# A change to a kernel

A Trainium2 kernel in Tile. Each change is traced through the code before it is run; then its result is given, and at the end why.

## The inputs

From the reference program:

~~~python
D_MODEL = 1024
BATCH = 1
SEQ = 512
DEPTH = 1
EPS = 1e-6
D_FF = 2816
N_MOD = 9
GLA_HEADS = 4
GLA_DK = D_MODEL // 2
GLA_DV = D_MODEL
GLA_HK = GLA_DK // GLA_HEADS
GLA_HV = GLA_DV // GLA_HEADS
GLA_RANK = 16
GLA_TAU = 16.0
GLA_CHUNK = 64
FOX_HEADS = 16
FOX_HD = D_MODEL // FOX_HEADS
FOX_W = FOX_HEADS * FOX_HD
Q_BLOCK = 128
SPLITS = (GLA_DK, GLA_DK, GLA_DV, GLA_RANK, GLA_DV, FOX_W, FOX_W, FOX_W, FOX_HEADS, D_MODEL, D_MODEL)
IN_COLS = 2 * GLA_DK + 2 * GLA_DV + GLA_RANK + 3 * FOX_W + FOX_HEADS + 2 * D_MODEL
kernel_name = "hybrid_gla_fox_macaron_adaln"
_drawn_inputs = setup_inputs
def setup_inputs(seed: int = 0) -> dict:
    key = jax.random.key(seed)
    ks = jax.random.split(key, 20)
    L, D = DEPTH, D_MODEL
    nrm = jax.random.normal
    def w(k, shape, fan_in):
        return nrm(k, shape, jnp.float32) * fan_in ** -0.5
    return {
        "x": nrm(ks[0], (BATCH, SEQ, D), jnp.float32),
        "c": nrm(ks[1], (BATCH, D), jnp.float32),
        "w_ada": w(ks[2], (L, D, N_MOD * D), D) * 0.5,
        "b_ada": 0.02 * nrm(ks[3], (L, N_MOD * D), jnp.float32),
        "g_pre": 1.0 + 0.05 * nrm(ks[4], (L, 3, D), jnp.float32),
        "g_post": 1.0 + 0.05 * nrm(ks[5], (L, 3, D), jnp.float32),
        "w_gu1": w(ks[6], (L, D, 2 * D_FF), D),
        "w_dn1": w(ks[7], (L, D_FF, D), D_FF),
        "w_gu2": w(ks[8], (L, D, 2 * D_FF), D),
        "w_dn2": w(ks[9], (L, D_FF, D), D_FF),
        "w_in": w(ks[10], (L, D, IN_COLS), D),
        "w_a2": w(ks[11], (L, GLA_RANK, GLA_DK), GLA_RANK),
        "b_a": 0.1 * nrm(ks[12], (L, GLA_DK), jnp.float32),
        "b_f": 1.0 + 0.1 * nrm(ks[13], (L, FOX_HEADS), jnp.float32),
        "g_gla": 1.0 + 0.05 * nrm(ks[14], (L, GLA_DV), jnp.float32),
        "w_pa": w(ks[15], (L, GLA_DV, D), GLA_DV),
        "w_pb": w(ks[16], (L, FOX_W, D), FOX_W),
        "w_out": w(ks[17], (L, D, D), D),
    }
def setup_inputs(seed=0):
    import zlib
    import numpy as np
    out = dict(_drawn_inputs(seed))
    spreads = {}
    factors = {'g_post': 3.108, 'b_a': 4.853, 'b_f': 62.576, 'g_gla': 5.291}
    for name, (base, spread) in spreads.items():
        noise = np.random.default_rng([zlib.crc32(name.encode()), seed]).standard_normal(out[name].shape)
        drawn = base * np.exp(spread * noise) if base else spread * noise
        out[name] = __import__('jax').numpy.asarray(drawn.astype(out[name].dtype))
    for name, factor in factors.items():
        out[name] = (out[name] * factor).astype(out[name].dtype)
    return out
~~~

## The kernel

This version passes the check below. Parts that the changes do not touch are left out, as marked.

~~~python
from contextlib import ExitStack, contextmanager
import concourse.bass as bass
import concourse.tile as tile
from concourse import mybir
from concourse.masks import make_identity
from concourse._compat import with_exitstack
F32 = mybir.dt.float32
F32R = mybir.dt.float32r
U8 = mybir.dt.uint8
BF16 = mybir.dt.bfloat16
AF = mybir.ActivationFunctionType
ALU = mybir.AluOpType
P = 128
T = 512
D = 1024
NT = T // P
KD = D // P
DFF = 2816
KF = DFF // P
EPS = 1e-6
QA, KA, VA, AL, RA, QB, KB, VB, FB, GA, GB = (
    0, 512, 1024, 2048, 2064, 3088, 4112, 5136, 6160, 6176, 7200)
LEVELS = (64, 32, 16, 8, 4, 2, 1)
NEG = -1e30
NU = 69
NTMP = 4
NRAW = 4
NW = 5
NMM = 6
LOOK = 4
SEVEN = (2, 3, 4, 6, 7, 8, 9)
KTAIL = 6
ROWS_A = (4, 5, 5, 4)
@with_exitstack
def tile_hybrid_layer(
    ctx: ExitStack, tc: tile.TileContext,
    x, c, w_ada, b_ada, g_pre, g_post, w_gu1, w_dn1, w_gu2, w_dn2,
    w_in, w_a2, b_a, b_f, g_gla, w_pa, w_pb, w_out, out,
):
    nc = tc.nc
    x, out = x[0], out[0]
    w_ada, b_ada, g_pre, g_post = w_ada[0], b_ada[0], g_pre[0], g_post[0]
    w_in, w_a2, b_a, b_f, g_gla = w_in[0], w_a2[0], b_a[0], b_f[0], g_gla[0]
    w_pa, w_pb, w_out = w_pa[0], w_pb[0], w_out[0]
    sb = ctx.enter_context(tc.tile_pool(name="sb", bufs=1))
    dr = ctx.enter_context(tc.tile_pool(name="dr", bufs=1, space=bass.MemoryType.DRAM))
    pm = ctx.enter_context(tc.tile_pool(name="pm", bufs=NMM, space=bass.MemoryType.PSUM))
    pa = ctx.enter_context(tc.tile_pool(name="pa", bufs=8 - NMM, space=bass.MemoryType.PSUM))
    uid = [0]
    def nm(s):
        uid[0] += 1
        return f"{s}_{uid[0]}"
    def unit(dt=F32, shape=(P, 512)):
        return sb.tile(list(shape), dt, tag="u", bufs=NU, name=nm("u"))
    def tmp(shape=(P, 512), dt=F32):
        return sb.tile(list(shape), dt, tag="t2", bufs=NTMP, name=nm("t2"))
    def junk(n=512):
        return sb.tile([P, n], BF16, tag="jk", bufs=1, name=nm("jk"))
    def acc(shape=(P, 512)):
        return pm.tile(list(shape), F32, tag="mm", name=nm("mm"))
    def aux(shape=(P, 512)):
        return pa.tile(list(shape), F32, tag="aux", name=nm("aux"))
    def small(n, tag="sm", bufs=16):
        return sb.tile([P, n], F32, tag=tag, bufs=bufs, name=nm(tag))
    def after_inst(i, j):
        tc.add_manual_dep(i, j.name, mybir.DependencyInfo(
            mybir.DependencyClass.NoSync, mybir.DependencyReason.DATA), reason="in_order")
    @contextmanager
    def in_order(last):
        start = len(nc.cur_bb.bb.instructions)
        yield
        for i in list(nc.cur_bb.bb.instructions)[start:]:
            if i.engine in last:
                after_inst(i, last[i.engine])
            last[i.engine] = i
    @contextmanager
    def not_before(last):
        start = len(nc.cur_bb.bb.instructions)
        yield
        for i in list(nc.cur_bb.bb.instructions)[start:]:
            if i.engine in last:
                after_inst(i, last[i.engine])
    ident = sb.tile([P, P], F32, tag="ident", name="ident")
    make_identity(nc, ident)
    ones_r = sb.tile([P, P], F32R, tag="ones", name="ones")
    ones = ones_r.bitcast(F32)
    nc.vector.memset(ones, 1.0)
    mhalf = sb.tile([P, 4], F32, tag="mhalf", name="mhalf")
# ... lines 89 to 95 left out
    ]
    xt = [None] * NT
    def load_x(src, pin, between=()):
        for t in range(NT):
            xt[t] = [unit(), unit()]
            for h in range(2):
                i = (nc.scalar if between and h else nc.sync).dma_start(
                    xt[t][h], src[t * P:(t + 1) * P, h * 512:(h + 1) * 512])
                if pin:
                    tc.keep_in_program_order(i)
                if between and not h:
                    nc.sync.dma_start(*between.pop(0))
    load_x(x, False, small_loads)
    xd = dr.tile([T, D], F32, name="xd")
    cols = sb.tile([P, 108], F32, tag="cols", name="cols")
    csil = sb.tile([P, 8], F32, tag="csil", name="csil")
    def small_columns():
        rps = aux((P, P))
        nc.tensor.transpose(rps[:, :108], rows[:108, :], ident[:108, :108])
        nc.vector.tensor_copy(cols, rps[:, :108])
        cth = small(8)
        nc.scalar.activation(cth, cols[:, 96:104], AF.Tanh, scale=0.5)
        nc.vector.scalar_tensor_tensor(csil, cth, 1.0, cols[:, 96:104], ALU.add, ALU.mult)
        nc.vector.tensor_scalar(csil, csil, 0.5, None, ALU.mult)
    def raw_load(src, shape):
        raw = sb.tile([P] + list(shape), F32, tag="raw", bufs=NRAW, name=nm("raw"))
        nc.sync.dma_start(raw, src)
        return raw
    def split_added(raw, shape):
        hi = sb.tile([P] + list(shape), F32R, tag="whi", bufs=NW, name=nm("whi"))
        lo = sb.tile([P] + list(shape), F32R, tag="wlo", bufs=NW, name=nm("wlo"))
        nc.scalar.copy(hi, raw)
        nc.scalar.activation(lo, raw, AF.Copy, scale=-1.0)
        nc.gpsimd.dma_start(lo.bitcast(F32), raw, accum_op=ALU.add)
        return hi, lo
    def split(raw, shape, eng=None):
        hi = sb.tile([P] + list(shape), F32R, tag="whi", bufs=NW, name=nm("whi"))
        lo = sb.tile([P] + list(shape), F32R, tag="wlo", bufs=NW, name=nm("wlo"))
        nc.scalar.copy(hi, raw)
        (eng or nc.vector).tensor_tensor(lo, raw, hi.bitcast(F32), ALU.subtract)
        return hi, lo
    class Block:
        def __init__(self, w, k0, nk, c0, ncol):
            self.args, self.st = (w, k0, nk, c0, ncol), 1024 // ncol
            self.parts, self.raw = [None] * nk, {}
        def spans(self, a, b):
            nk = self.args[2]
            return [(r, min(self.st, nk - r)) for r in range(a, nk if b is None else b, self.st)]
        def fetch(self, a=0, b=None):
            w, k0, nk, c0, ncol = self.args
            for r, n in self.spans(a, b):
                if r not in self.raw:
                    src = w[(k0 + r) * P:(k0 + r + n) * P, c0:c0 + ncol].rearrange("(k p) c -> p k c", p=P)
                    self.raw[r] = raw_load(src, (n, ncol))
        def load(self, a=0, b=None, eng=None):
            self.fetch(a, b)
            for r, n in self.spans(a, b):
                if self.parts[r] is None:
                    hi, lo = split(self.raw[r], (n, self.args[4]), eng)
                    for j in range(n):
                        self.parts[r + j] = (hi[:, j, :], lo[:, j, :])
        def __getitem__(self, k):
            return self.parts[k]
    PARTS = ((0, 0), (0, 1), (1, 0))
    def mm3(ps, a, b, first, last):
        for n, (i, j) in enumerate(PARTS):
            nc.tensor.matmul(ps, a[i], b[j], start=first and n == 0, stop=last and n == 2)
    def cut(pair, cs):
        return pair[0][:, cs], pair[1][:, cs]
    def hilo(hi, lo, src, eng=None):
        nc.scalar.copy(hi, src)
        (eng or nc.vector).tensor_tensor(lo, src, hi.bitcast(F32), ALU.subtract)
    def ada_acc(src):
        a = tmp()
        for kh in range(4):
            raw = sb.tile([P, 2, 512], F32, tag="raw", bufs=NRAW, name=nm("raw"))
            src(raw, kh)
            for j in range(2):
                k = kh * 2 + j
                if k == 0:
                    nc.vector.tensor_scalar(a, raw[:, j, :], csil[:, 0:1], None, ALU.mult)
                else:
                    nc.vector.scalar_tensor_tensor(a, raw[:, j, :], csil[:, k:k + 1], a, ALU.mult, ALU.add)
        return a
    def two_parts(a):
        pair = unit(F32R), unit(F32R)
        hilo(*pair, a)
        return pair
    def ada_fetch_first(ch):
        w2 = w_ada[:, 0:2 * D].rearrange("(k p) (m c) -> p k m c", p=P, m=2)
        us = []
        for k in range(KD):
            u = unit()
            nc.sync.dma_start(u.rearrange("p (m c) -> p m c", m=2), w2[:, k, :, ch * 256:(ch + 1) * 256])
            us.append(u)
        return us
    def ada_sum_a(us, ks):
        for k in ks:
            nc.scalar.activation(us[k], us[k], AF.Copy, scale=csil[:, k:k + 1])
            if k:
                nc.gpsimd.tensor_tensor(us[0], us[0], us[k], ALU.add)
    def ada_sum_b(us, k0):
        a = tmp()
        nc.vector.tensor_scalar(a, us[k0], csil[:, k0:k0 + 1], None, ALU.mult)
        for k in range(k0 + 1, KD):
            nc.vector.scalar_tensor_tensor(a, us[k], csil[:, k:k + 1], a, ALU.mult, ALU.add)
        nc.vector.tensor_tensor(a, a, us[0], ALU.add)
        return a
    def col_pair():
        return (sb.tile([P, KD], F32, tag="shc", bufs=2, name=nm("shc")),
                sb.tile([P, KD], F32, tag="scc", bufs=2, name=nm("scc")))
    def mod_cols(shc, scc, i, ch):
        w2 = w_ada[:, 3 * i * D:(3 * i + 2) * D].rearrange("(k p) (m c) -> p k m c", p=P, m=2)
        def src(raw, kh):
            for m in range(2):
                nc.sync.dma_start(raw[:, :, m * 256:(m + 1) * 256],
                                  w2[:, 2 * kh:2 * kh + 2, m, ch * 256:(ch + 1) * 256])
        a = ada_acc(src)
        def rest():
            mod_turn(shc, scc, i, ch, mod_reduce(a))
        return rest
    def mod_reduce(a):
        ps = aux((P, 4))
        for j in range(4):
            nc.tensor.matmul(ps[:, j:j + 1], a[:, j * P:(j + 1) * P], ones[:, 0:1], start=True, stop=True)
        return ps
    def mod_turn(shc, scc, i, ch, ps):
        js = slice(2 * ch, 2 * ch + 2)
        b0 = 24 * i + 2 * ch
        g0 = 72 + 8 * i + 2 * ch
        nc.vector.scalar_tensor_tensor(scc[:, js], ps[:, 2:4], 1.0, cols[:, b0 + 8:b0 + 10], ALU.add, ALU.add)
        nc.vector.tensor_tensor(shc[:, js], ps[:, 0:2], cols[:, b0:b0 + 2], ALU.add)
        nc.vector.tensor_tensor(scc[:, js], scc[:, js], cols[:, g0:g0 + 2], ALU.mult)
    def mod_gate(g, i, h, factor):
        c0 = (3 * i + 2) * D + h * 512
# ... lines 231 to 235 left out
        def src(raw, kh):
            nc.sync.dma_start(raw, w_ada[kh * 256:(kh + 1) * 256, c0:c0 + 512].rearrange("(k p) c -> p k c", p=P))
# ... lines 238 to 240 left out
        def rest():
            ps = aux()
            nc.tensor.matmul(ps, ones_r, hi, start=True, stop=False)
            nc.tensor.matmul(ps, ones_r, lo, start=False, stop=True)
            nc.vector.scalar_tensor_tensor(gs, ps, factor, gs, ALU.mult, ALU.mult)
        return rest
    def rstd_of(s0, s1, width):
        n = s1.shape[1]
        ms = small(n)
        if s0 is None:
            nc.gpsimd.tensor_scalar(ms, s1, 1.0 / width, EPS, ALU.mult, ALU.add)
        else:
            e0 = small(n)
            nc.gpsimd.tensor_scalar(e0, s0, 1.0, width * EPS, ALU.mult, ALU.add)
            nc.gpsimd.tensor_scalar(ms, s1, e0, 1.0 / width, ALU.add, ALU.mult)
        r = small(n)
        nc.gpsimd.tensor_tensor(r, ms, mhalf[:, 0:n], ALU.pow)
        return r
    def sumsq(src, dst):
        nc.scalar.activation(junk(src.shape[-1]), src, AF.Square, accum_out=dst)
    def h_tiles():
        return [(unit(F32R), unit(F32R)) for _ in range(KD)]
    def x_stat(t):
        ss = small(2)
        for h in range(2):
            sumsq(xt[t][h], ss[:, h:h + 1])
        return rstd_of(ss[:, 0:1], ss[:, 1:2], D)
    def x_norm(t, r):
        xn = []
        for h in range(2):
            xx = tmp()
            nc.vector.tensor_scalar(xx, xt[t][h], r, None, ALU.mult)
            xn.append(xx)
        return xn
    def x_turned(tp, xn, dp, bank=aux):
        ps = bank((P, 2, 256))
        for j in range(2):
            d = 2 * dp + j
            for e in range(2):
                nc.tensor.transpose(ps[:, j, e * P:(e + 1) * P], xn[e][d // 4][:, (d % 4) * P:(d % 4 + 1) * P], ident)
        return ps
    def make_h(tp, hs, shc, scc, keep=None):
        xn = [x_norm(2 * tp + e, x_stat(2 * tp + e)) for e in range(2)]
        ts = slice(tp * 256, (tp + 1) * 256)
        for dp in range(4):
            ps = x_turned(tp, xn, dp)
            ht = (tmp if keep is None else lambda s: unit(F32, s))((P, 2, 256))
            if keep is not None:
                keep[tp, dp] = ht
            for j in range(2):
                d = 2 * dp + j
                nc.vector.tensor_scalar(ht[:, j], ps[:, j], scc[:, d:d + 1], shc[:, d:d + 1], ALU.mult, ALU.add)
                hilo(hs[d][0][:, ts], hs[d][1][:, ts], ht[:, j], nc.gpsimd)
    def post_first(y, g, ss, yg):
        for t in range(NT):
            nc.vector.tensor_tensor(yg[t], y[t], g, ALU.mult)
            sumsq(y[t], ss[t][:, 0:1])
    def post_second(t, y, g, ss, yg):
        y1 = tmp()
        sumsq(y, ss[t][:, 1:2])
        nc.vector.tensor_tensor(y1, y, g, ALU.mult)
        r = rstd_of(ss[t][:, 0:1], ss[t][:, 1:2], D)
        nc.vector.scalar_tensor_tensor(xt[t][0], yg[t], r, xt[t][0], ALU.mult, ALU.add)
        nc.vector.scalar_tensor_tensor(xt[t][1], y1, r, xt[t][1], ALU.mult, ALU.add)
    def gu_blocks(w_gu, jb):
        return Block(w_gu, 0, KD, jb * 256, 256), Block(w_gu, 0, KD, DFF + jb * 256, 256)
    def gu_matmuls(ps, gw, uw, hs, ks, ts, js=range(4), late=False):
        for j in js:
            cs = slice(j // 2 * P, (j // 2 + 1) * P)
            p_, w_ = ps[j // 2][j % 2], (gw, uw)[j % 2]
            for n, (k, i, e) in enumerate([(k, *ie) for k in ks for ie in PARTS] if not late else
                                          [(k, *ie) for ie in ((0, 0), (1, 0), (0, 1)) for k in ks]):
                nc.tensor.matmul(p_[:, ts], w_[k][i][:, cs], hs[k][e][:, ts],
                                 start=ks[0] == 0 and n == 0, stop=ks[-1] == KD - 1 and n == 3 * len(ks) - 1)
    def right_sides(h4):
        n, at = h4
        sums = [[], [], [], []]
        for k in range(0, 4, n):
            b11, b12, b21, b22 = at(0, k), at(1, k), at(0, 4 + k), at(1, 4 + k)
            t3, t1, t2, t4 = b12, unit(F32, (P, n, 256)), b22, b21
            nc.vector.tensor_tensor(t1, b12, b11, ALU.subtract)
            nc.vector.tensor_tensor(t3, b22, b12, ALU.subtract)
            nc.vector.tensor_tensor(t2, b22, t1, ALU.subtract)
            nc.vector.tensor_tensor(t4, b21, t2, ALU.subtract)
            for to, t in zip(sums, (t1, t2, t3, t4)):
                if k % 2 == 0:
                    to.append((unit(F32R, (P, 2, 256)), unit(F32R, (P, 2, 256))))
                hilo(*[part[:, k % 2:k % 2 + n] for part in to[-1]], t)
        return [lambda k, e, s=s: s[k // 2][e][:, k % 2] for s in sums]
    class Seven:
        N = 7
        def __init__(self, wa, wb, hs, rs, turned=False, added=()):
            self.w, self.turned, self.added = (wa, wb), turned, added
            b11, b21, b22 = [lambda k, e, k0=k0, ts=ts: hs[k0 + k][e][:, ts] for k0, ts in
                             ((0, slice(0, 256)), (4, slice(0, 256)), (4, slice(256, 512)))]
            t1, t2, t3, t4 = rs
            self.right, self.left = (b11, t2, t1, t3, b21, t4, b22), []
        def prep(self, n):
            wa, wb = self.w
            if n == 0:
                wa.fetch(0, 4)
                wb.fetch()
                wa.fetch()
                self.a = [wa.raw[0], wa.raw[4], wb.raw[0], wb.raw[4]]
            a11, a12, a21, a22 = self.a
            if n == 1:
                nc.vector.tensor_tensor(a21, a21, a22, ALU.add)
                nc.vector.tensor_tensor(a11, a21, a11, ALU.subtract)
            elif n == 3:
                nc.vector.tensor_tensor(a21, a22, a11, ALU.subtract)
            part = (a11, a11, a21, a21, a12, a22, a12)[n]
            self.left.append((split_added if n in self.added else split)(part, (4, 256)))
            if n == 4:
                nc.vector.tensor_tensor(a12, a12, a11, ALU.subtract)
        def run(self, n):
            if n == 0:
                self.x, self.y, self.z = [acc((P, 2, 256)) for _ in range(3)]
            ps, first = (self.x, self.y, self.z, self.y, self.x, self.y, self.z)[n], n < 3
            left, right = self.left[n], self.right[n]
            for k in range(4):
                for j in range(2):
                    js = slice(j * P, (j + 1) * P)
                    for m, (i, e) in enumerate(PARTS):
                        w_, h_ = left[i][:, k], right(k, e)
                        nc.tensor.matmul(ps[:, j], *((h_[:, js], w_) if self.turned else (w_[:, js], h_)),
                                         start=first and k + j + m == 0, stop=k == 3 and m == 2,
                                         skip_group_check=True)
            if n == 0:
                self.p1 = tmp((P, 2, 256))
                nc.scalar.copy(self.p1, ps)
            elif n == 1:
                self.u2 = self.plus(ps, self.p1)
            elif n == 3:
                self.u3 = self.plus(ps, self.p1)
                self.plus(self.z, self.u3, self.u3)
            elif n == 6:
                self.plus(self.y, self.p1, self.p1)
                self.plus(ps, self.u2, self.u2)
        def plus(self, ps, a, out=None):
            o = tmp((P, 2, 256)) if out is None else out
            nc.vector.tensor_tensor(o, ps, a, ALU.add)
            return o
        def result(self):
            return ((self.x, self.u2), (self.p1, self.u3))
    def seven(w_gu, jb, hs, rs, act):
        s = Seven(*gu_blocks(w_gu, jb), hs, rs)
        for n in range(s.N):
            s.prep(n)
        for n in range(s.N):
            s.run(n)
        gates, ups = s.result()
        a = [(unit(F32R), unit(F32R)) for _ in range(2)]
        for h in range(2):
            th = tmp((P, 2, 256))
            nc.scalar.activation(th, gates[h], AF.Silu)
            nc.vector.tensor_tensor(th, th, ups[h], ALU.mult)
            for j in range(2):
                ts = slice(h * 256, (h + 1) * 256)
                hilo(a[j][0][:, ts], a[j][1][:, ts], th[:, j])
        act.extend(a)
    def ffn(w_gu, w_dn, hs, extra, gate, after, ps=None, by_seven=(), keep=None,
            source=None):
        act = []
        for jb in range(KF // 2):
# ... lines 405 to 409 left out
            if ps is None:
# ... lines 411 to 416 left out
                for ts in (slice(0, 256), slice(256, 512)) if jb == 0 else (slice(0, 512),):
                    for kk in range(0, KD, 4):
                        gu_matmuls(ps, gw, uw, hs, range(kk, kk + 4), ts)
                if late:
                    late()
            for pg, pu in ps:
                th = tmp()
                nc.scalar.activation(th, pg, AF.Silu)
                nc.vector.tensor_tensor(th, th, pu, ALU.mult)
                a = (unit(F32R), unit(F32R))
                hilo(a[0], a[1], th)
                act.append(a)
            ps = None
        down(w_dn, act, gate, after, source, extra)
    def down(w, act, gate, after, source=None, extra=()):
        nk = len(act)
        ss = [small(2, "ss", 4) for _ in range(NT)]
        yg = None
        g = []
        for dh in range(2):
            if dh == 1 and source is not None:
                load_x(source, True)
            ys = [acc() for _ in range(NT)]
            groups = [(k, 2) for k in range(0, nk, 2)]
            if dh == 1:
                groups = groups[:-KTAIL // 2] + [(nk - KTAIL, KTAIL)]
            for k0, n in groups:
                wp = Block(w, k0, n, dh * 512, 512)
                wp.load()
                if dh == 0 and k0 % 4 == 0:
                    rest = gate(g, k0 // 4) if k0 < 8 else extra.pop(0)() if extra else None
                for t in range(NT):
                    ts = slice(t * P, (t + 1) * P)
                    for k in range(n):
                        mm3(ys[t], cut(act[k0 + k], ts), wp[k], k0 + k == 0, k0 + k == nk - 1)
                if dh == 0 and k0 % 4 == 2 and rest:
                    rest()
            if dh == 0:
                yg = [unit() for _ in range(NT)]
                post_first(ys, g[0], ss, yg)
            else:
                for t in range(NT):
                    post_second(t, ys[t], g[1], ss, yg)
                    after(t)
    sh1, sc1 = col_pair()
    hs = h_tiles()
    xT = [unit() for _ in range(KD)]
    for u in xT:
        nc.gpsimd.memset(u[:, 0:1], 0.0)
# ... lines 466 to 468 left out
    with in_order(last):
# ... lines 470 to 477 left out
        def norm(t):
            xx = sb.tile([P, D], F32, tag="wlo", bufs=NW, name=nm("xn"))
            for h in range(2):
                nc.vector.tensor_scalar(xx[:, h * 512:(h + 1) * 512], xt[t][h], rs_[t], None, ALU.mult)
            xn.append([xx[:, 0:512], xx[:, 512:1024]])
        for t in range(NT):
            rs_.append(x_stat(t))
            if t == 1:
                norm(0)
                small_columns()
        def turn(tp, dp, eng):
            ps = x_turned(tp, xn[2 * tp:2 * tp + 2], dp, (aux, acc)[dp % 2])
            for j in range(2):
                eng(xT[2 * dp + j][:, tp * 256:(tp + 1) * 256], ps[:, j])
        def modulated(ch, a, n):
            mod_turn(sh1, sc1, 0, ch, mod_reduce(a))
# ... lines 494 to 499 left out
            for e in range(2):
                d = 2 * ch + e
                hilo(hs[d][0], hs[d][1], ht[e])
            if ch < 3:
                ada_sum_a(ada[ch + 1], range(n, ROWS_A[ch + 1]))
# ... lines 505 to 511 left out
        for dp in range(4):
            turn(1, dp, nc.scalar.copy)
        a = ada_sum_b(ada[0], ROWS_A[0])
        first[0].load(0, 4)
        first[1].load(0, 4, nc.gpsimd)
        modulated(0, a, 3)
        for ch in range(4):
            ks, part = (2 * ch, 2 * ch + 1), 3 if ch < 3 else 4
            gu_matmuls(ps0, *first, hs, ks, slice(0, 512), range(part), True)
            if ch < 3:
                a = ada_sum_b(ada[ch + 1], ROWS_A[ch + 1])
                if ch == 1:
                    first[0].load(4, 8)
                    first[1].load(4, 8, nc.gpsimd)
                modulated(ch + 1, a, (5, 4, 0)[ch])
            gu_matmuls(ps0, *first, hs, ks, slice(0, 512), range(part, 4), True)
    sh2, sc2 = col_pair()
    extra = [lambda ch=ch: mod_cols(sh2, sc2, 1, ch) for ch in range(4)]
    nxt = []
    def after1(t):
        if t == 0:
            nxt.append(h_tiles())
        if t % 2:
            make_h(t // 2, nxt[-1], sh2, sc2)
        for h in range(2):
            nc.sync.dma_start(xd[t * P:(t + 1) * P, h * 512:(h + 1) * 512], xt[t][h])
    with not_before(last):
        ffn(w_gu1[0], w_dn1[0], hs, extra, lambda g, h: mod_gate(g, 0, h, 0.5), after1, ps0, SEVEN,
            (1, lambda tp, k: xT[k][:, tp * 256:(tp + 1) * 256].unsqueeze(1)), x)
    hs = nxt[-1]
    sh3, sc3 = col_pair()
    extra = [lambda ch=ch: mod_cols(sh3, sc3, 2, ch) for ch in range(4)]
    halves = (slice(0, 64), slice(64, P))
    class Fill:
        def __init__(self):
            self.steps, self.at, self.loaded = [], 0, 0
        def add(self, load, run):
            self.steps.append((load, run))
        def run(self, n=None):
            n = len(self.steps) - self.at if n is None else n
            for _ in range(min(n, len(self.steps) - self.at)):
                while self.loaded < min(len(self.steps), self.at + 1 + LOOK):
                    self.steps[self.loaded][0]()
                    self.loaded += 1
                self.steps[self.at][1]()
                self.at += 1
        def mark(self):
            return len(self.steps)
        def until(self, mark):
            self.run(mark - self.at)
        def extra(self, fn):
            late = []
            self.add(lambda: late.append(fn()), lambda: late[0]())
        def nat(self, c0, evac):
            blk = Block(w_in, 0, KD, c0, 512)
            ps = []
            def step(kb, tp):
                if not ps:
                    ps.extend(acc() for _ in range(NT))
                for t in (2 * tp, 2 * tp + 1):
                    for k in (2 * kb, 2 * kb + 1):
                        mm3(ps[t], cut(hs[k], slice(t * P, (t + 1) * P)), blk[k], k == 0, k == KD - 1)
                    if kb == 3:
                        evac(t, ps[t])
            for kb in range(4):
                for tp in range(2):
                    self.add(lambda kb=kb, tp=tp: None if tp else blk.load(2 * kb, 2 * kb + 2),
                             lambda kb=kb, tp=tp: step(kb, tp))
        def tr(self, todo, evac):
            ps = []
            def step(kk, n):
                if not ps:
                    ps.extend(acc() for _ in todo)
                wp, j, src = todo[n]
                src = src()
                for k in range(kk, kk + 4):
                    mm3(ps[n], cut(wp[k], slice(j * P, (j + 1) * P)), src[k], k == 0, k == KD - 1)
                if kk and n == len(todo) - 1:
                    evac(ps)
            for kk in (0, 4):
                for n in range(len(todo)):
                    self.add(lambda kk=kk, n=n: todo[n][0].load(kk, kk + 4), lambda kk=kk, n=n: step(kk, n))
        def qk(self, qc, kc, scale, dst):
            qw, kw = Block(w_in, 0, KD, qc, 256), Block(w_in, 0, KD, kc, 256)
            def evac(ps):
                for e in range(2):
                    q, k = unit(), unit()
                    nc.scalar.activation(q, ps[2 * e], AF.Copy, scale=scale)
                    nc.scalar.copy(k, ps[2 * e + 1])
                    dst.append((q, k))
            self.tr([(w_, e, lambda: hs) for e in range(2) for w_ in (qw, kw)], evac)
        def qk_one(self, qc, kc, scale, dst):
            qw, kw = Block(w_in, 0, KD, qc, P), Block(w_in, 0, KD, kc, P)
            def evac(ps):
                q, k = unit(), unit()
                nc.scalar.activation(q, ps[0], AF.Copy, scale=scale)
                nc.scalar.copy(k, ps[1])
                dst.append((q, k))
            self.tr([(w_, 0, lambda: hs) for w_ in (qw, kw)], evac)
        def qk_parts(self, qc, kc, scale, dst):
            qw, kw = Block(w_in, 0, KD, qc, P), Block(w_in, 0, KD, kc, P)
            def evac(ps):
                late.append(lambda: parts(*ps))
            def parts(q, k):
                qx, ky, kx = [(unit(F32R), unit(F32R)) for _ in range(3)]
                for e in range(2):
                    n, o = halves[e], halves[1 - e]
                    nc.scalar.copy(ky[e][n], k[n])
                    nc.vector.tensor_tensor(kx[e][n], k[n], ky[e][n].bitcast(F32), ALU.subtract)
                    nc.scalar.activation(qx[e][n], q[n], AF.Copy, scale=scale)
                    nc.vector.scalar_tensor_tensor(qx[e][o], q[n], scale, qx[e][n].bitcast(F32),
                                                   ALU.mult, ALU.subtract)
                    nc.vector.tensor_copy(kx[e][o], ky[e][n])
                    nc.scalar.copy(ky[e][o], kx[e][n])
                dst.append((qx, ky, kx))
            self.tr([(w_, 0, lambda: hs) for w_ in (qw, kw)], evac)
    F = Fill()
    late = []
    vb = [[unit(), unit()] for _ in range(NT)]
    for g in range(2):
        F.nat(VB + g * 512, lambda t, ps, g=g: nc.scalar.copy(vb[t][g], ps))
    fqk = []
    F.qk_parts(QB, KB, 0.125, fqk)
    F.until(8)
    rawg = sb.tile([P, KD, P], F32, tag="raw", bufs=NRAW, name="rawg")
    nc.gpsimd.memset(rawg, 0.0)
    nc.sync.dma_start(rawg[:, :, 0:16], w_in[:, AL:AL + 16].rearrange("(k p) c -> p k c", p=P))
    nc.sync.dma_start(rawg[:, :, 32:48], w_in[:, FB:FB + 16].rearrange("(k p) c -> p k c", p=P))
    gw_ = sb.tile([P, KD, P], F32R, tag="whi", bufs=NW, name="gw")
    nc.scalar.copy(gw_, rawg)
    nc.vector.tensor_tensor(gw_[:, :, 64:112], rawg[:, :, 0:48], gw_[:, :, 0:48].bitcast(F32), ALU.subtract)
    gps = acc()
    for k in range(KD):
        for e in range(2):
            nc.tensor.matmul(gps, gw_[:, k], hs[k][e], start=k + e == 0, stop=k + e == KD)
    z, zl = unit(), tmp()
    nc.vector.tensor_copy(zl[0:48], gps[64:112])
    nc.vector.tensor_tensor(z[0:48], gps[0:48], zl[0:48], ALU.add)
    def stacked(parts):
        u = unit(F32R)
        nc.gpsimd.memset(u[0:80].bitcast(F32), 0.0)
        def fill(src):
            i = parts.index(0) * 32
            hi = u[i:i + 16]
            nc.scalar.copy(hi, src)
            for n, e in enumerate(parts):
                if n * 32 != i:
                    o = u[n * 32:n * 32 + 16]
                    if e:
                        nc.vector.tensor_tensor(o, src, hi.bitcast(F32), ALU.subtract)
                    else:
                        nc.vector.tensor_copy(o, hi)
        return u, fill
    alow, fill_alow = stacked((0, 0, 1))
    fill_alow(z[0:16])
    fcol = small(1)
    nc.sync.dma_start(fcol[32:48], b_f.unsqueeze(1))
    mneg = sb.tile([P, P], F32, tag="mneg", name="mneg")
    nc.gpsimd.memset(mneg, 0.0)
    nc.gpsimd.affine_select(out=mneg, in_=mneg, compare_op=ALU.is_ge, fill=NEG, base=0,
                            pattern=[[-1, P]], channel_multiplier=1)
    def lsig(u, z, bias, e, l):
        nc.scalar.activation(u, z, AF.Identity, bias=bias)
        nc.scalar.activation(e, z, AF.Abs, bias=bias)
        nc.scalar.activation(e, e, AF.Exp, scale=-1.0)
        nc.vector.tensor_scalar(l, e, 1.0, None, ALU.add)
        nc.vector.scalar_tensor_tensor(e, l, -1.0, e, ALU.add, ALU.subtract)
        def rest():
            nc.scalar.activation(l, l, AF.Ln)
            nc.vector.tensor_tensor(l, l, e, ALU.subtract)
            nc.vector.scalar_tensor_tensor(u, u, 0.0, l, ALU.min, ALU.subtract)
        return rest
    fu, fe, fl = unit(), unit(), unit()
    f_ = slice(32, 48)
    lsig(fu[f_], z[f_], fcol[f_], fe[f_], fl[f_])()
    Fr = unit()
    for i in range(NT):
        cs = slice(i * P, (i + 1) * P)
        nc.vector.tensor_tensor_scan(
            Fr[f_, cs], ones[f_, :], fu[f_, cs],
            0.0 if i == 0 else Fr[f_, i * P - 1:i * P], ALU.mult, ALU.add)
    Fd = dr.tile([16, T], F32, name="Fd")
    nc.sync.dma_start(Fd, Fr[f_])
    ftp = aux((P, 4, 16))
    for i in range(NT):
        nc.tensor.transpose(ftp[:, i, :], Fr[f_, i * P:(i + 1) * P], ident[f_, f_])
    Ft = sb.tile([P, 4, 16], F32, tag="ft", name="Ft")
    nc.vector.tensor_copy(Ft, ftp)
    ob = []
    def packed():
        return unit(), unit(), unit(F32, (P, 256))
    def s_at(u, i):
        return (u[1][:, 384:512], u[2], u[1][:, 0:384], u[0])[i]
    def p_at(u, j):
        return (u[0], u[1][:, 0:384], u[2], u[1][:, 384:512])[j]
    def fox_scores(p, qx, ky, kx, fill):
        S, nmx, rs = [], [], []
        for e in range(2):
# ... lines 710 to 712 left out
            s = packed()
            for i in range(NT):
                n = (i + 1) * P
                nc.gpsimd.tensor_scalar(s_at(s, i), fb[:, 0:n], -1.0, Ft[:, i, h:h + 1], ALU.mult, ALU.add)
# ... lines 717 to 720 left out
            rs.append(small(4))
        for i in range(NT):
            if i == 2:
                fill()
            n = (i + 1) * P
            sps = []
            for e in range(2):
                ts = slice(i * P, (i + 1) * P)
                sp = acc()
                nc.tensor.matmul(sp[:, 0:n], qx[e][:, ts], ky[e][:, 0:n], start=True, stop=False)
                nc.tensor.matmul(sp[:, 0:n], qx[e][:, ts], kx[e][:, 0:n], start=False, stop=True)
                sps.append(sp)
            for e in range(2):
# ... lines 734 to 736 left out
    def fox_soft(state):
        S, nmx, rs = state
        for e in range(2):
            nc.vector.tensor_scalar(nmx[e], nmx[e], -1.0, None, ALU.mult)
            for i in range(NT):
                nc.scalar.activation(s_at(S[e], i), s_at(S[e], i), AF.Exp, bias=nmx[e][:, i:i + 1],
                                     accum_out=rs[e][:, i:i + 1])
            nc.vector.reciprocal(rs[e], rs[e])
            for i in range(NT):
                nc.vector.tensor_scalar(s_at(S[e], i), s_at(S[e], i), rs[e][:, i:i + 1], None, ALU.mult)
    def fox_turn(state):
        S = state[0]
        PT = []
        for e in range(2):
            pt = packed()
            for js in ((0,), (1, 3), (2,)):
                tp = (acc if e and 0 in js else aux)()
                off = 0
                for j in js:
                    for i in range(j, NT):
                        nc.tensor.transpose(tp[:, off:off + P], s_at(S[e], i)[:, j * P:(j + 1) * P], ident)
                        off += P
                nc.scalar.copy(pt[(0, 1, 2)[js[0]]][:, 0:off], tp[:, 0:off])
            PT.append(pt)
        return PT
    def fox_out(p, PT):
        po = acc()
        for j in range(NT):
            for e in range(2):
                h = 2 * p + e
                nc.tensor.matmul(po[64 * e:64 * e + 64, j * P:T], vb[j][h // 8][:, (h % 8) * 64:(h % 8 + 1) * 64],
                                 p_at(PT[e], j), start=j == 0, stop=j == NT - 1)
        o = (unit(F32R), unit(F32R))
        hilo(o[0], o[1], po)
        ob.append(o)
    def sig_tanh(ps):
        th = tmp()
        nc.scalar.activation(th, ps, AF.Tanh, scale=0.5)
        return th
    marks = [F.mark()]
    for p in range(1, 8):
# ... lines 778 to 781 left out
    gb, mb = [], []
    def gate_b(db):
        gw = Block(w_in, 0, KD, GB + db * 256, 256)
        def evac(ps):
            for p_ in ps:
                g = unit()
                nc.scalar.activation(g, p_, AF.Tanh, scale=0.5)
                gb.append(g)
        F.tr([(gw, 0, lambda: hs), (gw, 1, lambda: hs)], evac)
    def merge_b(db):
        pw = Block(w_pb, 0, KD, db * 256, 256)
        def evac(ps):
            for p_ in ps:
                m = gb[len(mb)]
                nc.vector.scalar_tensor_tensor(m, m, 1.0, p_, ALU.add, ALU.mult)
                mb.append(m)
        F.tr([(pw, 0, lambda: ob), (pw, 1, lambda: ob)], evac)
# ... lines 799 to 802 left out
    start_b = F.mark()
    for db in range(4):
        if db:
            gate_b(db)
        merge_b(db)
    end_b = F.mark()
    def evacuate():
        while late:
            late.pop(0)()
    F.until(marks[0])
    evacuate()
    F.until(marks[1] - 1)
    st = [fox_scores(0, *fqk[0], lambda: F.run(1))]
    evacuate()
    F.run(1)
    for p in range(8):
        fox_soft(st[p])
        if p < 7:
            F.run(1)
            st.append(fox_scores(p + 1, *fqk[p + 1], lambda: F.run(1) if p == 6 else None))
        if p < 6:
            F.until(marks[p + 2] - 1)
        else:
            F.run(2 if p == 6 else 3)
        PT = fox_turn(st[p])
        F.run(1)
        fox_out(p, PT)
        evacuate()
# ... lines 831 to 835 left out
        if p < 7:
            F.run(1)
    F.until(start_b + 4)
    B, rest = [], []
    for h in range(4):
        zp = acc()
        nc.tensor.matmul(zp, wa2[0:80, h * P:(h + 1) * P], alow[0:80], start=True, stop=True)
        u = unit()
        rest.append(lsig(u, zp, cols[:, 104 + h:105 + h], unit(), unit()))
        B.append(u)
    for h in range(4):
        rest[h]()
        for i in range(NT):
            cs = slice(i * P, (i + 1) * P)
            nc.vector.tensor_tensor_scan(B[h][:, cs], ones, B[h][:, cs], 0.0, ALU.mult, ALU.add)
    masks = sb.tile([P, len(LEVELS), 256], U8, tag="masks", name="masks")
    for li, Lv in enumerate(LEVELS):
        nb = P // (2 * Lv)
        mf = tmp((P, 64))
# ... lines 855 to 858 left out
        nc.gpsimd.affine_select(out=mv, in_=mv, compare_op=ALU.is_ge, fill=0.0, base=Lv - 1,
                                pattern=[[2 * Lv, nb], [0, Lv]], channel_multiplier=-1)
        nc.vector.tensor_copy(masks[:, li, :].rearrange("p (i c) -> p i c", i=4),
                              mf.unsqueeze(1).to_broadcast([P, 4, 64]))
    F.until(end_b)
    oa = []
    tv = lambda a: a.rearrange("p (i c) -> p i c", c=P)
    hv = lambda a, Lv: a.rearrange("p (b w l) -> p b w l", w=2, l=Lv)
    class Head:
        def __init__(self, b, q, k, v, sr, gg):
            self.b, self.q, self.k, self.v, self.sr, self.gg = b, q, k, v, sr, gg
        def level(self, Lv):
            bv = self.b.rearrange("p (b l) -> p b l", l=2 * Lv)
            El, Xl = unit(), unit()
            nc.gpsimd.tensor_tensor(El.rearrange("p (b l) -> p b l", l=2 * Lv), bv,
                                    bv[:, :, Lv - 1:Lv].to_broadcast([P, T // (2 * Lv), 2 * Lv]), ALU.subtract)
            Ev, Xv = hv(El, Lv), hv(Xl, Lv)
            nc.scalar.activation(Ev[:, :, 0], Ev[:, :, 0], AF.Exp, scale=-0.0625)
            nc.scalar.activation(Ev[:, :, 1], Ev[:, :, 1], AF.Exp, scale=0.0625)
            nc.vector.tensor_tensor(Xv[:, :, 0], hv(self.k, Lv)[:, :, 0], Ev[:, :, 0], ALU.mult)
            nc.vector.tensor_tensor(Xv[:, :, 1], hv(self.q, Lv)[:, :, 1], Ev[:, :, 1], ALU.mult)
            return Xl
        def prep(self):
            b = self.b
            self.qd, self.kd = unit(), unit()
            Eb, X = unit(), unit()
            nc.scalar.activation(Eb, b, AF.Exp, scale=0.0625)
            nc.vector.tensor_tensor(self.qd, self.q, Eb, ALU.mult)
            nc.gpsimd.tensor_tensor(tv(X), tv(b), tv(b)[:, :, P - 1:P].to_broadcast([P, 4, P]), ALU.subtract)
            nc.scalar.activation(X, X, AF.Exp, scale=-0.0625)
            nc.vector.tensor_tensor(self.kd, self.k, X, ALU.mult)
            kd, kx = self.kd, unit(F32, (P, 4, P))
            e1, e2 = Eb[:, 2 * P - 1:2 * P], Eb[:, 3 * P - 1:3 * P]
            nc.vector.tensor_scalar(kx[:, 0], kd[:, 0:P], e1, None, ALU.mult)
            nc.vector.tensor_scalar(kx[:, 1], kd[:, P:2 * P], e2, None, ALU.mult)
            nc.vector.tensor_scalar(kx[:, 2], kx[:, 0], e2, None, ALU.mult)
            self.kx = kx
            self.xs = [self.level(Lv) for Lv in LEVELS[:2]]
        def blocks(self):
            kd, kx, qd, q, k = self.kd, self.kx, self.qd, self.q, self.k
            p1, p2, p0 = acc(), acc(), acc()
            self.blk = {}
            for n, (j, i) in enumerate(((0, 1), (1, 2), (2, 3), (0, 2), (1, 3), (0, 3))):
                lhs = kd[:, j * P:(j + 1) * P] if n < 3 else kx[:, n - 3]
                pp, m = (p1, n) if n < 4 else (p2, n - 4)
                nc.tensor.matmul(pp[:, m * P:(m + 1) * P], lhs, qd[:, i * P:(i + 1) * P], start=True, stop=True)
                self.blk[(j, i)] = (n // 4, m)
            for i in range(NT):
                cs = slice(i * P, (i + 1) * P)
                nc.tensor.matmul(p0[:, cs], k[:, cs], q[:, cs], start=True, stop=True)
                self.blk[(i, i)] = (2, i)
            self.at = [(unit(F32R), unit(F32R)), (unit(F32R, (P, 256)), unit(F32R, (P, 256)))]
            hilo(*self.at[0], p1)
            hilo(*self.at[1], p2[:, 0:256])
            self.ad = unit()
            nc.vector.tensor_tensor(tv(self.ad), tv(p0), ident.unsqueeze(1).to_broadcast([P, 4, P]), ALU.mult)
        def levels(self, fill):
            AD, xs = self.ad, self.xs
            for li, Lv in enumerate(LEVELS):
                n1 = P // (2 * Lv)
                pl = aux((P, 256))
                m = P - Lv
                for i in range(NT):
                    nc.tensor.matmul(pl[:m, i * 64:(i + 1) * 64].rearrange("p (b l) -> p b l", l=Lv),
                                     xs[li][:, i * P:i * P + m], hv(xs[li], Lv)[:, i * n1:(i + 1) * n1, 1],
                                     start=True, stop=True)
                if li + 2 < len(LEVELS):
                    xs.append(self.level(LEVELS[li + 2]))
                fill(li)
                nc.vector.copy_predicated(hv(AD, Lv)[:m, :, 1], masks[:m, li, :].rearrange("p (b l) -> p b l", l=Lv),
                                          pl[:m].rearrange("p (b l) -> p b l", l=Lv))
            self.at.append((unit(F32R), unit(F32R)))
            hilo(*self.at[2], AD)
        def product(self):
            po = [acc(), acc()]
            ss = small(4)
            os_ = [po[i // 2][:, (i % 2) * 256:(i % 2 + 1) * 256] for i in range(NT)]
            for i in range(NT):
                for j in range(i + 1):
                    w_, m = self.blk[(j, i)]
                    mm3(os_[i], cut(self.at[w_], slice(m * P, (m + 1) * P)), self.v(j), j == 0, j == i)
                sumsq(os_[i], ss[:, i:i + 1])
            r = rstd_of(None, ss, 256.0)
            self.of = []
            for i in range(NT):
                if i % 2 == 0:
                    o2 = unit(F32, (P, 2, 256))
                o = o2[:, i % 2]
                nc.vector.scalar_tensor_tensor(o, os_[i], r[:, i:i + 1], self.gg, ALU.mult, ALU.mult)
                nc.vector.scalar_tensor_tensor(o, o, 0.5, self.sr(i), ALU.mult, ALU.mult)
                self.of.append(o)
        def turn(self):
            for e in range(2):
                tp = aux()
                for i in range(NT):
                    nc.tensor.transpose(tp[:, i * P:(i + 1) * P], self.of[i][:, e * P:(e + 1) * P], ident)
                o = (unit(F32R), unit(F32R))
                hilo(o[0], o[1], tp)
                oa.append(o)
    va, sr, ggs = {}, {}, []
    ga = []
    def vr(hp):
        def ev_v(t, ps):
            va[hp, t] = unit(F32R), unit(F32R)
            hilo(*va[hp, t], ps)
        def ev_r(t, ps):
            th = sig_tanh(ps)
            sr[hp, t] = unit()
            nc.vector.scalar_tensor_tensor(sr[hp, t], th, 1.0, ps, ALU.add, ALU.mult)
        F.nat(VA + hp * 512, ev_v)
        F.nat(RA + hp * 512, ev_r)
    def gate_a(db):
        gw = Block(w_in, 0, KD, GA + db * 256, 256)
        def evac(ps):
            for p_ in ps:
                g = unit()
                nc.scalar.activation(g, p_, AF.Tanh, scale=0.5)
                ga.append(g)
        F.tr([(gw, 0, lambda: hs), (gw, 1, lambda: hs)], evac)
    vr_end = []
    vr(0)
    vr_end.append(F.mark())
    F.qk(QA + 256, KA + 256, P ** -0.5, gqk)
    gqk_end = F.mark()
    vr(1)
    vr_end.append(F.mark())
    for db in range(4):
        gate_a(db)
    heads = []
    for h in range(4):
        if h % 2 == 0:
            gg = unit()
            tc.keep_in_program_order(nc.sync.dma_start(gg, g_gla[h * 256:h * 256 + 512].partition_broadcast(P)))
        es = slice((h % 2) * 256, (h % 2 + 1) * 256)
        heads.append(lambda h=h, es=es, gg=gg: Head(
            B[h], *gqk[h], lambda j: cut(va[h // 2, j], es), lambda i: sr[h // 2, i][:, es], gg[:, es]))
    hd = heads[0]()
    hd.prep()
    F.run(2)
    prev = None
    for h in range(4):
        hd.blocks()
        F.run(1)
        nxt_hd = []
        def fill(li):
            F.run(2 if h == 0 or li < 4 else 1)
            if li == 0 and prev:
                prev.turn()
            if li == 4 and h < 3:
                if h == 1:
                    F.until(gqk_end)
                nxt_hd.append(heads[h + 1]())
                nxt_hd[0].prep()
        hd.levels(fill)
        if h == 0:
            F.until(vr_end[0])
        if h == 2:
            F.until(vr_end[1])
        if h:
            F.run(1)
        hd.product()
        prev, hd = hd, (nxt_hd[0] if nxt_hd else None)
    F.run(1)
    prev.turn()
    F.run()
    mrg = []
    def merge_a(db):
        pw = Block(w_pa, 0, KD, db * 256, 256)
        def evac(ps):
            for e in range(2):
                g = ga[2 * db + e]
                nc.vector.scalar_tensor_tensor(g, g, 1.0, ps[e], ALU.add, ALU.mult)
                nc.vector.tensor_tensor(g, g, mb[2 * db + e], ALU.add)
                m = (unit(F32R), unit(F32R))
                nc.scalar.activation(m[0], g, AF.Copy, scale=0.5)
                nc.vector.scalar_tensor_tensor(m[1], g, 0.5, m[0].bitcast(F32), ALU.mult, ALU.subtract)
                mrg.append(m)
        F.tr([(pw, 0, lambda: oa), (pw, 1, lambda: oa)], evac)
    for db in range(4):
        merge_a(db)
    F.run()
    load_x(xd, True)
    h3 = {}
    xe = dr.tile([T, D], F32, name="xe")
    def after2(t):
        if t == 0:
            nxt.append(h_tiles())
        if t % 2:
            make_h(t // 2, nxt[-1], sh3, sc3, h3)
        for h in range(2):
            nc.sync.dma_start(xe[t * P:(t + 1) * P, h * 512:(h + 1) * 512], xt[t][h])
    down(w_out, mrg, lambda g, h: mod_gate(g, 1, h, 1.0), after2)
    def after3(t):
        for h in range(2):
            nc.sync.dma_start(out[t * P:(t + 1) * P, h * 512:(h + 1) * 512], xt[t][h])
    ffn(w_gu2[0], w_dn2[0], nxt[-1], [], lambda g, h: mod_gate(g, 2, h, 0.5), after3,
        by_seven=SEVEN, keep=(2, lambda tp, k: h3[tp, k // 2]), source=xe)
_INS = ['x', 'c', 'w_ada', 'b_ada', 'g_pre', 'g_post', 'w_gu1', 'w_dn1', 'w_gu2', 'w_dn2',
        'w_in', 'w_a2', 'b_a', 'b_f', 'g_gla', 'w_pa', 'w_pb', 'w_out']
_OUTS = [((1, 512, 1024), 'float32')]
def kernel(**inputs):
# ... lines 1060 to 1063 left out
    from concourse.bass_utils import run_bass_kernel_spmd as _run
    nc = _bacc.Bacc("TRN2", target_bir_lowering=False, num_devices=1)
    arrays, args = {}, []
    for name in _INS:
        a = _np.ascontiguousarray(inputs[name])
        arrays[f"in_{name}_dram"] = a
        args.append(nc.dram_tensor(f"in_{name}_dram", a.shape, _mybir.dt.from_np(a.dtype), kind="ExternalInput").ap())
    for i, (shape, dtype) in enumerate(_OUTS):
        dt = _mybir.dt.from_np(_np.dtype(dtype))
        args.append(nc.dram_tensor(f"out_{i}_dram", shape, dt, kind="ExternalOutput").ap())
# ... lines 1074 to 1078 left out
~~~

## The check

Each version is built for the chip and then run in the instruction-level simulator with its race detector on. The run must end, and the outputs must be finite and agree with the reference within bounds. A version can fail by a data race, a semaphore race, a deadlock, NaN or inf, wrong values, a read of memory that it has not written, or a refusal by the build. The simulator fills memory that was never written with NaN and refuses most reads of bytes that still belong to an earlier tile. Tile gives a tile its slot at its first write; tiles of one tag take their slots in the order in which the code first writes them, while other ready work may be reordered; a deadlock over slots is found when the kernel is built.

## Change 1, to the kernel above

~~~diff
--- before.py
+++ after.py
@@ -29,6 +29,7 @@
 NMM = 6
 LOOK = 4
 SEVEN = (2, 3, 4, 6, 7, 8, 9)
+ADDED = (5, 6)
 KTAIL = 6
 ROWS_A = (4, 5, 5, 4)
 @with_exitstack
@@ -600,6 +601,19 @@
                     nc.scalar.copy(k, ps[2 * e + 1])
                     dst.append((q, k))
             self.tr([(w_, e, lambda: hs) for e in range(2) for w_ in (qw, kw)], evac)
+        def seven(self, c0, evac, turned):
+            wa, wb = [Block(w_in, 0, KD, c0 + 256 * n, 256) for n in range(2)]
+            box = []
+            def load(n):
+                if n == 0:
+                    box.append(Seven(wa, wb, hs, hr, turned, ADDED))
+                box[0].prep(n)
+            def run(n):
+                box[0].run(n)
+                if n == Seven.N - 1:
+                    evac(box[0].result())
+            for n in range(Seven.N):
+                self.add(lambda n=n: load(n), lambda n=n: run(n))
         def qk_one(self, qc, kc, scale, dst):
             qw, kw = Block(w_in, 0, KD, qc, P), Block(w_in, 0, KD, kc, P)
             def evac(ps):
@@ -945,7 +959,7 @@
                     o2 = unit(F32, (P, 2, 256))
                 o = o2[:, i % 2]
                 nc.vector.scalar_tensor_tensor(o, os_[i], r[:, i:i + 1], self.gg, ALU.mult, ALU.mult)
-                nc.vector.scalar_tensor_tensor(o, o, 0.5, self.sr(i), ALU.mult, ALU.mult)
+                nc.vector.tensor_tensor(o, o, self.sr(i), ALU.mult)
                 self.of.append(o)
         def turn(self):
             for e in range(2):
@@ -957,24 +971,36 @@
                 oa.append(o)
     va, sr, ggs = {}, {}, []
     ga = []
+    hf = {}
+    def h_at(tp, k):
+        if k not in hf:
+            hf[k] = unit()
+            nc.vector.tensor_tensor(hf[k], hs[k][0].bitcast(F32), hs[k][1].bitcast(F32), ALU.add)
+        return hf[k][:, tp * 256:(tp + 1) * 256].unsqueeze(1)
+    hr = right_sides((1, h_at))
     def vr(hp):
-        def ev_v(t, ps):
-            va[hp, t] = unit(F32R), unit(F32R)
-            hilo(*va[hp, t], ps)
-        def ev_r(t, ps):
-            th = sig_tanh(ps)
-            sr[hp, t] = unit()
-            nc.vector.scalar_tensor_tensor(sr[hp, t], th, 1.0, ps, ALU.add, ALU.mult)
-        F.nat(VA + hp * 512, ev_v)
-        F.nat(RA + hp * 512, ev_r)
+        def ev_v(res):
+            for t in range(NT):
+                va[hp, t] = unit(F32R), unit(F32R)
+                for c in range(2):
+                    cs = slice(c * 256, (c + 1) * 256)
+                    hilo(va[hp, t][0][:, cs], va[hp, t][1][:, cs], res[c][t // 2][:, t % 2])
+        def ev_r(res):
+            for t in range(NT):
+                sr[hp, t] = unit()
+                for c in range(2):
+                    nc.scalar.activation(sr[hp, t][:, c * 256:(c + 1) * 256], res[c][t // 2][:, t % 2], AF.Silu)
+        F.seven(VA + hp * 512, ev_v, True)
+        F.seven(RA + hp * 512, ev_r, True)
     def gate_a(db):
-        gw = Block(w_in, 0, KD, GA + db * 256, 256)
-        def evac(ps):
-            for p_ in ps:
-                g = unit()
-                nc.scalar.activation(g, p_, AF.Tanh, scale=0.5)
-                ga.append(g)
-        F.tr([(gw, 0, lambda: hs), (gw, 1, lambda: hs)], evac)
+        def evac(res):
+            for c in range(2):
+                for j in range(2):
+                    g = unit()
+                    for h in range(2):
+                        nc.scalar.activation(g[:, h * 256:(h + 1) * 256], res[c][h][:, j], AF.Tanh, scale=0.5)
+                    ga.append(g)
+        F.seven(GA + db * 256, evac, False)
     vr_end = []
     vr(0)
     vr_end.append(F.mark())
@@ -982,7 +1008,7 @@
     gqk_end = F.mark()
     vr(1)
     vr_end.append(F.mark())
-    for db in range(4):
+    for db in (0, 2):
         gate_a(db)
     heads = []
     for h in range(4):
@@ -1001,7 +1027,7 @@
         F.run(1)
         nxt_hd = []
         def fill(li):
-            F.run(2 if h == 0 or li < 4 else 1)
+            F.run(2 if li < 3 else 1)
             if li == 0 and prev:
                 prev.turn()
             if li == 4 and h < 3:
~~~

### Trace

1. The diff, in order.
 - `ADDED = (5, 6)`: parts 5 and 6 go through `split_added`.
 - `Fill.seven`: seven load/run steps over two 256-column blocks of `w_in`. It touches tags raw, whi, wlo, mm and t2.
 - `product`: the 0.5 factor is dropped and one `tensor_tensor` is used.
 - `h_at`, `hr`: 8 sum tiles, temporaries and the right sides, all in tag "u".
 - `vr`: evacuation from `res[c][t // 2][:, t % 2]`; `sr` by Silu.
 - `gate_a`: two column blocks per call, with db in (0, 2).
 - `fill`: fewer steps per level.

2. Are the algebra and indices right? `result()` is `((x, u2), (p1, u3))`, which is column block by token half, as `seven` reads it for gates and ups. With `turned`, the stationary is `h_[:, js]` [128,128] and the moving operand is `w_` [128,256], so `ps[:, j]` holds token block j by 256 columns. For t=3, c=1 the read is `res[1][1][:, 1]`, which is tokens 384–511 and columns 256–511. For the gates, db=0 covers GA+0..511 and db=2 covers GA+512..1023, so `ga` gets 8 entries in order. Silu(z) equals 0.5·z·(tanh(z/2)+1), so dropping 0.5 agrees. These indices hold.

3. Is `split_added` legal? `lo` gets −raw on ScalarE, then `nc.gpsimd.dma_start(lo.bitcast(F32), raw, accum_op=ALU.add)`. The Trainium skill ties accumulate to DMAs issued from GpSimd, and both sides are float32, so there is no cast. Rounding −raw gives −hi, and raw−hi is the residual. The skill warns of other accesses to the same bytes during an accumulate; the activation before it and the matmul after it touch the same tile, so Tile orders them. Part 6 reads `a12` after its subtract at n=4, again one tile.

4. Do raw, whi and wlo fit? One Seven fetches 4 raws (NRAW=4), and its 7 preps all precede the next Seven's fetch. With LOOK=4, loads reach at+4, so five weight pairs are live against NW=5, and the pair for at+4 reuses the one consumed at at−1. The mm tag holds three accumulators per Seven against six slots. `blocks` takes three more, and these are freed by evacuations. No cycle appears in these tags alone.

5. Who writes `hr`? For each k, `h_at` fills `hf[k]` before its first slice is used. `right_sides` then overwrites b12, b22 and b21 in place, each after its last use. With n=1 the views are (P,1,256), matching `part[:, k % 2:k % 2 + 1]`. Each of four sums holds two hi/lo pairs, so 4·2·2 = 16 units. `Seven.right` reads them through the last `gate_a`, so they live through nearly all the heads.

6. Does tag "u" still fit NU=69? At the start of the heads:
 - `hs` 16, `B` 4, `mb` 8 (the `gb` tiles in place), `hr` 16.
 - `gqk` for heads 0 and 1, 4. Its queueing is among lines left out, but `gqk[0]` and `gqk[1]` must exist, since `QA + 256` supplies only the next two.
 - `gg` 2, because the loop building `heads` writes both tiles before any head runs.
 That is 50.

7. Head 0. Steps run: 2, then 1, then fills 2,2,2,1,1,1,1, giving 13; `F.until(vr_end[0])` reaches 14. `ev_v` adds 8 `va` tiles at step 7 and `ev_r` adds 4 `sr` tiles at step 14. At step 14 the live set is hs 16, B 3, mb 8, gqk 2, hr 16, gg 2, at 6, va 8, sr 4, plus head 1's qd, kd, kx and two xs (5). That is 70 against 69. Is it already a deadlock? No: head 0's product matmuls read only `at` and `va` and write the mm tag, so they can run ahead of the last `sr` write and free the six `at` tiles.

8. Head 1. `blocks` frees qd, kd and kx, then takes at 4 and ad 1. `turn` of head 0 turns `of` 2 into `oa` 4. It squeezes through: `of` is freed by the e=1 transposes, and xs[1] by the next `pl` matmuls. Afterwards the live set is hs 16, B 3, mb 8, gqk 2, hr 16, gg 2, va 8, sr 4, oa 4, at 4, ad 1 = 68, plus xs[2] = 69.

9. Next in program order is `level(LEVELS[3])` at li=1, which writes El and then Xl. El needs a slot: running the li=2 matmuls early frees xs[2], since `pl` is in tag aux and its slots are freed by `copy_predicated`. El then makes 69. Xl is first written by `Xv = k * Ev`, which reads El, so El stays. Can any other unit leave?
 - `at` waits for `product`, whose first matmul uses block (0,0) in `at[2]`, built from `ad` after all levels.
 - `ad`, B[1] and gqk[1] wait for levels still to come.
 - `va`, `sr` and the first `gg` wait for head 1's product; the second `gg` waits for later heads.
 - `oa` and `mb` wait for `merge_a`.
 - `hs` and `hr` wait for the second `vr` and the gates, whose evacuations write units later in the tag's order than Xl.
 None can leave, so Xl waits on work that waits on Xl.

10. How firm is a margin of one? Further on it grows. Step 22 ends the queued qk in head 1's li=3 and adds 4 units (heads 2 and 3). At li=4 the next head's `prep` asks for at least 5 more. With hs 16, B 2, mb 8, gqk 4, hr 16, gg 2, va 8, sr 4, oa 4, at 4 and ad 1 the total is already 69 before `prep` and any xs. Taking away the 16 of `hr` gives 53, so the earlier size fitted with room. An off-by-one would not rescue it.

11. Weighing. Indices, operand legality and the weight tags close. The "u" tag demands more than 69 tiles that cannot be released, on every schedule, because first writes in one tag keep program order. The slot deadlock is met while building, before any value is computed. The forecast is a deadlock over slots in tag "u" in head 1's levels.

Verdict before the run: it deadlocks (chance of passing: 8 in 100).

### Result

The version deadlocked.

~~~text
DeadlockException: Deadlock detected!
Tile u_1442_7681 (needed by I-7685, InstTensorTensor from kernel.py::892) is waiting for a slot of tag 'u' of pool 'sb' (bufs=69); all of that tag's slots are held by u_1128_5968, u_1129_5970, u_1180_6226, u_1181_6227, u_1195_6306, u_1199_6316, u_1203_6326, u_1221_6460, u_1222_6462, u_1239_6590, u_1240_6592, u_1257_6720, u_1258_6722, u_1264_6785, u_1265_6786, u_1266_6789, u_1267_6790, u_1268_6793, u_1269_6794, u_1270_6797, u_1271_6798, u_1278_6827, u_1279_6828, u_1280_6831, u_1281_6832, u_1282_6835, u_1283_6836, u_1284_6839, u_1285_6840, u_1289_6860, u_1290_6862, u_1350_7188, u_1351_7189, u_13 [cut]
Tile whi_1550_8266 (needed by I-8268, InstTensorCopy from kernel.py::128) is waiting for a slot of tag 'whi' of pool 'sb' (bufs=5); all of that tag's slots are held by whi_1496_7967, whi_1518_8078, whi_1523_8118, whi_1525_8147, whi_1544_8232.
Tile wlo_1551_8267 (needed by I-8269, InstActivation from kernel.py::129) is waiting for a slot of tag 'wlo' of pool 'sb' (bufs=5); all of that tag's slots are held by wlo_1497_7968, wlo_1519_8079, wlo_1524_8119, wlo_1526_8148, wlo_1545_8233.
Tile raw_1560_8343 (needed by I-8344, InstDMACopy from kernel.py::123) is waiting for a slot of tag 'raw' of pool 'sb' (bufs=4); all of that tag's slots are held by raw_1494_7963, raw_1495_7965, raw_1558_8339, raw_1559_8341.
If the tiles on a line above must be live at the same time, raise bufs= for their tag or give some of them another tag.
  line 1100, in kernel: with _tile.TileContext(nc) as tc:
~~~

## Trying a fix

Step 9 found it: `u_1442_7681`, needed by the `InstTensorTensor` at line 892, is `Xl`, with all 69 "u" slots held (list cut). The `hr = right_sides((1, h_at))` line pins 16; a repair can release them between uses. The whi, wlo and raw lines follow from it.

~~~diff
--- before.py
+++ after.py
@@ -607,5 +607,5 @@
             def load(n):
                 if n == 0:
-                    box.append(Seven(wa, wb, hs, hr, turned, ADDED))
+                    box.append(Seven(wa, wb, hs, [spilled(i) for i in range(4)], turned, ADDED))
                 box[0].prep(n)
             def run(n):
@@ -978,5 +978,25 @@
             nc.vector.tensor_tensor(hf[k], hs[k][0].bitcast(F32), hs[k][1].bitcast(F32), ALU.add)
         return hf[k][:, tp * 256:(tp + 1) * 256].unsqueeze(1)
-    hr = right_sides((1, h_at))
+    hrd = dr.tile([16 * P, 512], F32, name="hrd")
+    def hr_rows(i, k, e):
+        r = 4 * i + 2 * (k // 2) + e
+        return slice(r * P, (r + 1) * P)
+    def hr_cols(k):
+        return slice((k % 2) * 256, (k % 2 + 1) * 256)
+    def spill(sums):
+        for i, at in enumerate(sums):
+            for k in range(4):
+                for e in range(2):
+                    nc.sync.dma_start(hrd[hr_rows(i, k, e), hr_cols(k)], at(k, e).bitcast(F32))
+    spill(right_sides((1, h_at)))
+    def spilled(i):
+        box = {}
+        def at(k, e):
+            if (k // 2, e) not in box:
+                u = unit(F32R)
+                tc.keep_in_program_order(nc.sync.dma_start(u.bitcast(F32), hrd[hr_rows(i, k, e), :]))
+                box[k // 2, e] = u
+            return box[k // 2, e][:, hr_cols(k)]
+        return at
     def vr(hp):
         def ev_v(res):
~~~

The 16 sum tiles leave "u" once stored; each Seven reloads them two at a time, beside the matmuls that read them. Recounted in program order, head 1's `prep` needs about 61 slots and head 3's gate steps about 65, against 69. The mm tag still fits: three Seven accumulators plus three in `blocks`. New risks are the reloads into F32R tiles through a float32 view, and `split_added`, which no passing run has exercised. Most of the weight favours a pass. Chance of passing: 77 in 100.

The patched version passed the check.

The run confirms that the version builds without the slot deadlock and that its values agree, `split_added` and the float32 reloads included; it was not run on a chip. The patch cures the fault: all six Seven products stay, and each reads its sums from DRAM. It gives up sums that stay resident, so each product reloads them, pinned by `keep_in_program_order`; no run tested that pin alone. That no passing run had exercised `split_added` rested partly on left-out lines.

## Why change 1 failed

The deciding rule is the stated one: a tile of a tag gets its slot at its first write, in the order of the code, so the tile being written and the holders that no work able to run before that write can release must fit the tag's count together.

Before the change, the products behind `va`, `sr` and `ga` read `hs` itself through `F.nat` and `F.tr`. The "u" tag carried no sums through the heads, and every first write in `level` and `prep` got a slot.

The trace in hindsight. The forecast was right, and step 9 decided it. The counts in steps 6, 8 and 10 hold on a recount. Step 6 rested on left-out lines for `gqk[0]` and `gqk[1]`. The failing build settles step 10's doubt about a margin of one, since the blocked tile is the one that step 9 derived. It computed no values, so it left steps 2 and 3 open; the patched version, which keeps that algebra and `split_added`, bears both out. It also bears out step 4: raw, whi, wlo and mm kept their counts and closed once "u" had room.

To carry over. When a change keeps more tiles of a shared slot tag live, as with operands precomputed for later queued steps, add their count to the live tiles at each later first write of that tag. If the sum exceeds the count, check whether enough holders can be released without the waiting tile or one that comes later in the order.
